# A change to a kernel

A Trainium2 kernel in Tile. Each change is traced through the code before it is run; then its result is given, and at the end why.

## The inputs

From the reference program:

~~~python
D_MODEL = 1024
BATCH = 1
SEQ = 256
DEPTH = 2
HEAD_DIM = 64
N_HEADS = D_MODEL // HEAD_DIM
N_KV_HEADS = 4
GROUP = N_HEADS // N_KV_HEADS
ROPE_THETA = 10000.0
RMS_EPS = 1e-6
NEG_INF = -1e30
POS_INF = 1e30
IDX_HEADS = 8
IDX_DIM = HEAD_DIM
DSA_TOPK = 256
DSA_Q_BLOCK = 128
CMP_LEN = 32
CMP_STRIDE = 16
CMP_HIDDEN = 256
SLC_LEN = 64
SLC_TOPN = 16
WINDOW = 512
NSA_Q_BLOCK = 64
N_NSA_BRANCH = 3
D_FF = 256 * ((8 * D_MODEL // 3 + 255) // 256)
N_EXPERTS = 8
TOP_K_EXPERTS = 2
D_FF_EXPERT = 7 * D_MODEL // 2
N_A_LAYERS = max(1, DEPTH // 2)
N_B_LAYERS = DEPTH - N_A_LAYERS
N_DENSE_LAYERS = (DEPTH + 1) // 2
N_MOE_LAYERS = DEPTH // 2
A_WIDTHS = (N_HEADS * HEAD_DIM, N_KV_HEADS * HEAD_DIM, N_KV_HEADS * HEAD_DIM, IDX_HEADS * IDX_DIM, IDX_DIM, IDX_HEADS)
A_IN = sum(A_WIDTHS)
B_IN = N_HEADS * HEAD_DIM + N_NSA_BRANCH * N_HEADS
KV_WIDTH = 2 * N_NSA_BRANCH * N_KV_HEADS * HEAD_DIM
kernel_name = 'yoco_dsa_nsa_adaln_moe_trunk'
F32 = jnp.float32
~~~

The reference program's inputs, by name, type and shape:

~~~text
x: float32 [1, 256, 1024]
c: float32 [1, 1024]
positions: int32 [1, 256]
attn_gain: float32 [2, 1024]
ffn_gain: float32 [2, 1024]
w_ada: float32 [2, 1024, 6144]
b_ada: float32 [2, 6144]
a_w_in: float32 [1, 1024, 2120]
a_w_out: float32 [1, 1024, 1024]
b_w_q: float32 [1, 1024, 1072]
b_w_out: float32 [1, 1024, 1024]
kv_gain: float32 [1024]
w_kv_ada: float32 [1024, 2048]
b_kv_ada: float32 [2048]
w_kv: float32 [1024, 1536]
cmp_pe_k: float32 [32, 64]
cmp_w1_k: float32 [2048, 256]
cmp_w2_k: float32 [256, 64]
cmp_pe_v: float32 [32, 64]
cmp_w1_v: float32 [2048, 256]
cmp_w2_v: float32 [256, 64]
ffn_w_gate: float32 [1, 1024, 2816]
ffn_w_up: float32 [1, 1024, 2816]
ffn_w_down: float32 [1, 2816, 1024]
moe_w_router: float32 [1, 1024, 8]
moe_w_gate: float32 [1, 8, 1024, 3584]
moe_w_up: float32 [1, 8, 1024, 3584]
moe_w_down: float32 [1, 8, 3584, 1024]
final_gain: float32 [1024]
~~~

## The kernel

This version passes the check below. Parts that the changes do not touch are left out, as marked.

~~~python
from contextlib import ExitStack
import numpy as np
import concourse.bass as bass
import concourse.tile as tile
from concourse import mybir
from concourse.masks import make_identity
from concourse._compat import with_exitstack
F32 = mybir.dt.float32
F32R = mybir.dt.float32r
BF16 = mybir.dt.bfloat16
I32 = mybir.dt.int32
U32 = mybir.dt.uint32
AF = mybir.ActivationFunctionType
ALU = mybir.AluOpType
AX = mybir.AxisListType
PSUM = bass.MemoryType.PSUM
D = 1024
SEQ = 256
NT = 2
NH = 16
NKV = 4
GRP = 4
HD = 64
IDXH = 8
TOPK = 64
NCMP = 15
DFF = 2816
NE = 8
DFFE = 3584
# ... lines 30 to 36 stand in the diff
    0x3c23d70a, 0x3bf5b9b0, 0x3bb8449c, 0x3b8a2e77, 0x3b4f3e38, 0x3b1b690d, 0x3ae91528, 0x3aaec98e,
    0x3a83126f, 0x3a44948c, 0x3a136a16, 0x39dd1725, 0x39a5cb60, 0x3978a815, 0x393a7753, 0x390bd472],
    dtype=np.uint32).view(np.float32).reshape(1, 32)
@with_exitstack
def trunk(ctx: ExitStack, tc: tile.TileContext, I, out, dbg=None):
    nc = tc.nc
    V, S, G, T = nc.vector, nc.scalar, nc.gpsimd, nc.tensor
    dbg = dbg or {}
    def dump(name, ap):
        if name in dbg:
            nc.sync.dma_start(dbg[name], ap)
    const = ctx.enter_context(tc.tile_pool(name="const", bufs=1))
    small = ctx.enter_context(tc.tile_pool(name="small", bufs=3))
    psum = ctx.enter_context(tc.tile_pool(name="ps", bufs=1, space=PSUM))
    hlp = ctx.enter_context(tc.tile_pool(name="hl", bufs=4))
    rawp = ctx.enter_context(tc.tile_pool(name="raw", bufs=8))
    xrp = ctx.enter_context(tc.tile_pool(name="xr", bufs=1))
    phA = ctx.enter_context(ExitStack())
    vec = phA.enter_context(tc.tile_pool(name="vec", bufs=1))
    up = phA.enter_context(tc.tile_pool(name="up", bufs=1))
    stAda = ExitStack()
    adap = stAda.enter_context(tc.tile_pool(name="ada", bufs=1))
    once, ring = [], [lambda: rawp.tile([128, 2048], F32, name="raw")]
    def raw_tile():
        if once:
            return once.pop(0)()
        ring.append(ring.pop(0))
        return ring[-1]()
    def ps_mm():
        return psum.tile([128, 512], F32, name="mm", bufs=4)
    def ps_tp():
        return psum.tile([128, 512], F32, name="tp", bufs=2)
    def ps_y():
        return psum.tile([128, 512], F32, name="y", bufs=2)
    ccol = const.tile([128, 8], F32, name="ccol")
    nc.sync.dma_start(ccol, I["c"].rearrange("o (p j) -> (o p) j", j=8))
    cact = const.tile([128, 8], F32, name="cact")
    S.activation(cact, ccol, AF.Silu)
    identF = const.tile([128, 128], F32, name="identF")
    make_identity(nc, identF)
    identB = const.tile([128, 128], BF16, name="identB")
    make_identity(nc, identB)
    onesF = const.tile([128, 128], F32, name="onesF")
    G.memset(onesF, 1.0)
# ... lines 81 to 88 left out
    x_src = I["x"].rearrange("o (t p) d -> p (o t) d", p=128)
    vrow = adap.tile([40, 128], F32, name="vrow")
    nc.scalar.dma_start(vrow[0:16], I["attn_gain"].rearrange("l (k p) -> (l k) p", p=128))
    nc.scalar.dma_start(vrow[16:32], I["ffn_gain"].rearrange("l (k p) -> (l k) p", p=128))
    nc.scalar.dma_start(vrow[32:40], I["kv_gain"].rearrange("(k p) -> k p", p=128))
    brow = adap.tile([112, 128], F32, name="brow")
    nc.scalar.dma_start(brow[0:96], I["b_ada"].rearrange("l (k p) -> (l k) p", p=128))
    nc.scalar.dma_start(brow[96:112], I["b_kv_ada"].rearrange("(k p) -> k p", p=128))
    prow = const.tile([2, 128], I32, name="prow")
    nc.scalar.dma_start(prow, I["positions"].rearrange("o (t p) -> (o t) p", p=128))
    invb = const.tile([128, 32], F32, name="invb")
    inv = I["inv_freq"]
    nc.scalar.dma_start(invb, bass.AP(tensor=inv.tensor, offset=inv.offset, ap=[[0, 128], [1, 32]]))
    cb = const.tile([128, 256], F32, name="cb")
    G.memset(cb, 0.0)
    G.affine_select(cb[:, 128:256], cb[:, 128:256], pattern=[[-1, 128]], compare_op=ALU.is_ge, fill=NEG,
                    base=0, channel_multiplier=1)
    cbB = const.tile([128, 256], BF16, name="cbB")
    V.tensor_copy(cbB, cb)
    tp = ps_tp()
    T.transpose(tp[:, 0:40], vrow, identF[:40, :40])
    gcol = const.tile([128, 40], F32, name="gcol")
    V.tensor_copy(gcol, tp[:, 0:40])
    tp = ps_tp()
    T.transpose(tp[:, 0:112], brow, identF[:112, :112])
# ... lines 114 to 116 left out
    def zero_of(dep):
        zero = small.tile([128, 1], F32, name="hold", bufs=6)
        V.tensor_scalar(zero.bitcast(I32), dep.bitcast(I32), 0, None, op0=ALU.bitwise_and)
# ... lines 120 to 122 left out
    def hold_ada(dep):
        act[0] = small.tile([128, 8], F32, name="act", bufs=2)
        V.tensor_scalar(act[0], cact, zero_of(dep), None, op0=ALU.add)
    def ada(pool, w, col):
        acc = pool.tile([128, 1024], F32, name="acc", bufs=2)
        wv = w.rearrange("(p j) n -> p j n", j=8)
        for j0 in range(0, 8, 2):
            r = raw_tile().rearrange("p (j n) -> p j n", j=2)
            nc.sync.dma_start(r, wv[:, j0:j0 + 2, col:col + 1024])
            for j in range(2):
                cj = act[0][:, j0 + j:j0 + j + 1]
                if j0 + j == 0:
                    V.tensor_scalar(acc, r[:, j], cj, None, op0=ALU.mult)
                else:
                    V.scalar_tensor_tensor(acc, r[:, j], cj, acc, op0=ALU.mult, op1=ALU.add)
            yield acc
    def cols(acc, n):
        p = ps_tp()
        for k in range(n // 128):
            T.matmul(p[:, k:k + 1], acc[:, k * 128:(k + 1) * 128], onesF[:, 0:1], start=True, stop=True)
        return p[:, 0:n // 128]
    def as_shift(dst, p, b0):
        V.tensor_tensor(dst, p, b0, op=ALU.add)
    def as_scale(dst, p, b0, g):
        V.scalar_tensor_tensor(dst, p, 1.0, b0, op0=ALU.add, op1=ALU.add)
        V.tensor_tensor(dst, dst, g, op=ALU.mult)
    def to_cols(dst, b0, gain=None):
        def end(acc):
            p = cols(acc, 1024)
            if gain is None:
                as_shift(dst, p, bcol[:, b0:b0 + 8])
            else:
                as_scale(dst, p, bcol[:, b0:b0 + 8], gcol[:, gain:gain + 8])
        return end
    def bias_rows(name, l, col, pool):
        dst = pool.tile([128, D], F32, name=name)
        b = I["b_ada"]
        nc.sync.dma_start(dst, bass.AP(tensor=b.tensor, offset=b.offset + l * 6 * D + col, ap=[[0, 128], [1, D]]))
        return dst
    def to_rows(dst):
        def end(acc):
            for n in range(2):
                c = slice(n * 512, (n + 1) * 512)
                p = ps_tp()
                T.matmul(p, onesF, acc[:, c], start=True, stop=True)
                V.tensor_tensor(dst[:, c], dst[:, c], p, op=ALU.add)
        return end
    ada_jobs = []
    def ada_job(pool, w, col, end):
        def steps():
# ... lines 173 to 175 left out
        ada_jobs.append(steps())
    def fill(n=1):
        while n > 0 and ada_jobs:
# ... lines 179 to 181 left out
            except StopIteration:
                ada_jobs.pop(0)
    def ada_row(pool, w, col, end, bufs):
        wv = w.rearrange("(p j) n -> p j n", j=8)
        for n in range(2):
            p = ps_y()
            for j0 in (0, 4):
                r = raw_tile().rearrange("p (j n) -> p j n", j=4)
                nc.sync.dma_start(r, wv[:, j0:j0 + 4, col + n * 512:col + (n + 1) * 512])
                for j in range(4):
                    T.matmul(p[32 * j:32 * j + 32, :], cz[:, j0 + j], r[:, j], start=(j0 == 0),
# ... lines 193 to 195 left out
            S.copy(row, p)
            end(row, n)
    def row_to_cols(dst, b0, gain=None):
        def end(row, n):
            ns = slice(n * 4, n * 4 + 4)
            b = bcol[:, b0 + n * 4:b0 + n * 4 + 4]
            p = cols(row, 512)
            if gain is None:
                as_shift(dst[:, ns], p, b)
            else:
                as_scale(dst[:, ns], p, b, gcol[:, gain + n * 4:gain + n * 4 + 4])
        return end
    def row_to_rows(dst):
        def end(row, n):
            p = ps_tp()
            T.matmul(p, onesF, row, start=True, stop=True)
            c = slice(n * 512, (n + 1) * 512)
            V.tensor_tensor(dst[:, c], dst[:, c], p, op=ALU.add)
        return end
    def ada_pe(pool, w, col, end, bufs=2):
        ada_jobs.append(ada_row(pool, w, col, end, bufs))
# ... lines 217 to 222 left out
    def new_stats(after=None):
        zero = small.tile([128, 1], F32, name="zero", bufs=2)
        if after is None:
            G.memset(zero, 0.0)
        else:
            V.tensor_scalar(zero.bitcast(I32), after.bitcast(I32), 0, None, op0=ALU.bitwise_and)
        S.activation(zero, zero, AF.Sqrt)
        stats.append((small.tile([128, NT, 2], F32, name="ss", bufs=2), zero))
    def stat(t, n):
        ss, zero = stats[-1]
        junk = small.tile([128, 512], BF16, name="junk", bufs=1)
        S.activation(junk, h[:, t, n * 512:(n + 1) * 512], AF.Square, bias=zero, accum_out=ss[:, t, n:n + 1])
    def rstd(t, rs):
        ss = stats[-1][0]
        V.tensor_tensor(rs, ss[:, t, 0:1], ss[:, t, 1:2], op=ALU.add)
        V.tensor_scalar(rs, rs, 1.0 / D, EPS, op0=ALU.mult, op1=ALU.add)
        S.activation(rs, rs, AF.Sqrt)
        V.reciprocal(rs, rs)
    def rms(n=0, jobs=False):
        xr = xrp.tile([128, 2048], F32, name="xr").rearrange("p (t d) -> p t d", t=NT)
        res = []
        for t in range(NT):
            rs = small.tile([128, 1], F32, name="rs", bufs=4)
            rstd(t, rs)
            V.tensor_scalar(xr[:, t], h[:, t], rs, None, op0=ALU.mult)
            res.append(xr[:, t])
# ... lines 249 to 253 left out
    def split(hi, lo, src, zero=None, zhi=None):
        if zhi is None:
            S.copy(hi, src)
        else:
            S.activation(hi, src, AF.Identity, bias=zhi)
        if zero is None:
            V.tensor_tensor(lo, src, hi.bitcast(F32), op=ALU.subtract)
        else:
            V.scalar_tensor_tensor(lo, src, zero, hi.bitcast(F32), op0=ALU.add, op1=ALU.subtract)
    def new_u():
        return up.tile([128, 8, SEQ], F32R, name="uh"), up.tile([128, 8, SEQ], F32R, name="ul")
    def mod_T(xn, Ac, Bc, u=None, kks=range(4)):
        uh, ul = u or new_u()
        for kk in kks:
            p = ps_tp()
            for i in range(2):
                k = kk * 2 + i
                for t in range(NT):
                    T.transpose(p[:, i * 256 + t * 128:i * 256 + (t + 1) * 128], xn[t][:, k * 128:(k + 1) * 128], identF)
            for i in range(2):
                k = kk * 2 + i
                pk = p[:, i * 256:(i + 1) * 256]
                u = small.tile([128, SEQ], F32, name="u", bufs=2)
# ... lines 277 to 280 left out
    def stream(src, K, n, fills=0):
        sv = src.rearrange("(k p) n -> p k n", p=128)
        step = min(K, 4 if 256 < n < 512 else 2048 // n)
        for k in range(0, K, step):
            kn = min(step, K - k)
            rv = raw_tile()[:, 0:kn * n].rearrange("p (k n) -> p k n", k=kn)
            nc.sync.dma_start(rv, sv[:, k:k + kn])
            fill(fills)
            yield k, kn, rv
    HLW = 1024
    def split_parts(rv, kk, n):
        step = max(1, HLW // n)
        for k in range(0, kk, step):
            kn = min(step, kk - k)
            wh = hlp.tile([128, HLW], F32R, name="wh")
            wl = hlp.tile([128, HLW], F32R, name="wl")
            whv = wh[:, 0:kn * n].rearrange("p (k n) -> p k n", k=kn)
            wlv = wl[:, 0:kn * n].rearrange("p (k n) -> p k n", k=kn)
            split(whv, wlv, rv[:, k:k + kn], *(wait.pop(0) if wait else ()))
            for i in range(kn):
                yield k + i, whv[:, i], wlv[:, i]
    def parts(src, K, n, fills=0):
        for k0, kk, rv in stream(src, K, n, fills):
            for k, wh, wl in split_parts(rv, kk, n):
                yield k0 + k, wh, wl
    def mm3(dst, xh, xl, wh, wl, start, stop):
        T.matmul(dst, xh, wh, start=start, stop=False)
        T.matmul(dst, xl, wh, start=False, stop=False)
        T.matmul(dst, xh, wl, start=False, stop=stop)
    def proj(uh, ul, src, n, K=8, fills=0, tail=0):
        pt = [ps_mm() for _ in range(NT)]
        held = []
        for k, wh, wl in parts(src, K, n, fills):
# ... lines 314 to 321 left out
    def rope(ps, t, nh, dst, pool, dup=False, w=512):
# ... lines 323 to 339 left out
    def transposes(srcs):
        p = ps_tp()
        for i, s in enumerate(srcs):
            T.transpose(p[:, i * 128:(i + 1) * 128], s, identF)
        return p
# ... lines 345 to 368 left out
    V.tensor_scalar(red, red, MAGIC, None, op0=ALU.add)
    V.tensor_scalar(red, red, MAGIC, None, op0=ALU.subtract)
# ... lines 371 to 388 left out
    for q in range(2):
        p = ps_y()
        for j0 in range(0, 8, 2):
            r = raw_tile().rearrange("p (i j n) -> p i j n", i=2, j=2)
            for i in range(2):
                c0 = 1024 * (1 - i) + q * 512
# ... lines 395 to 417 left out
        for (c0, n), pt in zip(IDXC, pts):
            src = w_in[q * 512:(q + 1) * 512, c0:c0 + n]
            for k, wh, wl in parts(src, 4, n):
                for t in range(NT):
                    s = slice(t * 128, (t + 1) * 128)
                    k8 = q * 4 + k
# ... lines 424 to 427 left out
    ap_ = stA.enter_context(tc.tile_pool(name="attA", bufs=1))
# ... lines 429 to 469 left out
    for t in range(NT):
        rk = ap_.tile([128, 512], F32, name="rq", bufs=3)
# ... lines 472 to 495 left out
    Af1, Bf1 = column("Af1"), column("Bf1")
# ... lines 497 to 500 left out
    for t in range(NT):
        nk = (t + 1) * 128
        ts = slice(t * 128, (t + 1) * 128)
        for gg in range(2):
            po = ps_y()
            for g in (gg * 2, gg * 2 + 1):
# ... lines 507 to 514 left out
                for i in range(2):
                    mx = small.tile([128, 2], F32, name="mx")
# ... lines 517 to 535 left out
            gs = slice(gg * 4, gg * 4 + 4)
# ... lines 537 to 548 left out
    def gated(pool, pg, pu, n, sgb=2):
        sg = pool.tile([128, 512], F32, name="sg", bufs=sgb)
        S.activation(sg[:, 0:n], pg[:, 0:n], AF.Silu)
        V.tensor_tensor(sg[:, 0:n], sg[:, 0:n], pu[:, 0:n], op=ALU.mult)
        return sg
    def hidden_T(th, tl, sg, n):
        p = transposes([sg[:, i * 128:(i + 1) * 128] for i in range(n // 128)])
        pv = p[:, 0:n].rearrange("p (i t) -> p i t", t=128)
        kb = n // 128
        S.copy(th[:, 0:kb], pv)
        V.tensor_tensor(tl[:, 0:kb], pv, th[:, 0:kb].bitcast(F32), op=ALU.subtract)
        return th, tl
    stF = ExitStack()
    fp = stF.enter_context(tc.tile_pool(name="ffn", bufs=1))
# ... lines 563 to 577 left out
    def ffn_down(blocks, ht, last=False):
        c0 = blocks[0][0]
# ... lines 580 to 584 left out
        if not ff:
            ff.append(fp.tile([128, 2048], F32, name="ff").rearrange("p (t d) -> p t d", t=NT))
        for nn in range(2):
            c = slice(nn * 512, (nn + 1) * 512)
            py = [ps_y() for _ in range(NT)]
            held = []
            for k, wh, wl in parts(wd[c0:c0 + kb * 128, nn * 512:(nn + 1) * 512], kb, 512, fills=1):
# ... lines 592 to 594 left out
                for t in range(NT):
                    for k_, wh_, wl_ in held:
                        th, tl = ht[k_ // 4][t]
# ... lines 598 to 607 left out
    pend, ht = [], []
    for c0, n in chunks:
        pg = proj(uh, ul, wg[:, c0:c0 + n], n, fills=1)
        for b in pend[len(ht):]:
            ht.append(ffn_T(b))
        pu = proj(uh, ul, wu[:, c0:c0 + n], n, fills=1)
        cur = (c0, n, [gated(fp, pg[t], pu[t], n, 6) for t in range(NT)])
        if len(pend) == 2:
            ffn_down(pend, ht)
            pend, ht = [], []
# ... lines 618 to 626 left out
    bp = stB.enter_context(tc.tile_pool(name="attB", bufs=1))
    stC = ExitStack()
    cmp_ = stC.enter_context(tc.tile_pool(name="cmpB", bufs=1))
# ... lines 630 to 642 left out
    gf1 = bias_rows("gf1", 1, 5120, const)
# ... lines 644 to 663 left out
    for t in range(NT):
        rk = bp.tile([128, 512], F32, name="rq", bufs=2)
        rope(pt[t][:, 0:256], t, 4, rk, bp, dup=True)
        rv = bp.tile([128, 512], F32, name="rq", bufs=2)
        S.copy(rv.rearrange("p (n u d) -> p n u d", n=4, u=2),
               pt[t][:, 256:512].rearrange("p (n d) -> p n d", d=HD)[:, :, None, :].to_broadcast([128, 4, 2, HD]))
        for kt, src in zip(KT2, (rk, rv)):
# ... lines 671 to 677 left out
    for br in range(2):
        pt = proj(kh, kl, w_kv[:, (br + 1) * 512:(br + 2) * 512], 512, fills=1)
        for t in range(NT):
            rk = bp.tile([128, 512], F32, name="rq", bufs=2)
            rope(pt[t][:, 0:256], t, 4, rk, bp, dup=True)
            S.copy(vB[:, t, br], pt[t][:, 256:512])
            p = transposes([rk[:, i * 128:(i + 1) * 128] for i in range(4)])
            S.copy(kT[:, :, br, t * 128:(t + 1) * 128], p.rearrange("p (i t) -> p i t", i=4))
    Xs = []
    for kt, sfx in zip(KT2, "kv"):
        X = cmp_.tile([128, 16, NKV, NCMP], F32, name="X", bufs=2)
        pe_ = peT[sfx]
        for a in range(2):
            src = kt[:, :, 16 * a:16 * a + 240].rearrange("p g (n b u) -> p b g n u", n=15, b=8)
            for b in range(8):
                V.tensor_scalar(X[:, a * 8 + b], src[:, b, :, :, 0], pe_[:, a * 8 + b:a * 8 + b + 1], None, op0=ALU.add)
        Xs.append(X)
    ph = ps_mm()
    w1s = [stream(I["cmp_w1_" + sfx], 16, 256, fills=1) for sfx in "kv"]
    for pieces in zip(*w1s):
        j0, jn, _ = pieces[0]
        for j in range(j0, j0 + jn):
            for i, (X, (_, _, rv)) in enumerate(zip(Xs, pieces)):
                T.matmul(ph[64 * i:64 * i + 60, 0:256], X[:, j].rearrange("p g n -> p (g n)"), rv[:, j - j0],
# ... lines 702 to 708 left out
    for i, hr in enumerate(hid):
        p = ps_tp()
        ident = identF[64 * i:64 * i + 60, 64 * i:64 * i + 60]
        for cbk in range(2):
            T.transpose(p[:, cbk * 64:cbk * 64 + 60], hr[:, cbk * 128:(cbk + 1) * 128], ident)
# ... lines 714 to 717 left out
        hidT.append(hd)
    p = ps_tp()
    for cbk in range(2):
        T.matmul(p[:, 0:128], w2k[:, cbk].rearrange("p u d -> p (u d)"), hidT[0][:, cbk].rearrange("p g n -> p (g n)"),
# ... lines 722 to 727 left out
    p = ps_tp()
    for g in range(NKV):
        for cbk in range(2):
            hv = cmp_.tile([128, 4, 32], F32, name="hv", bufs=2)
            V.tensor_copy(hv, hidT[1][:, cbk, None, g, :].to_broadcast([128, 4, 32]))
            T.matmul(p[:, g * 64:(g + 1) * 64], hv.rearrange("p i n -> p (i n)"), w2v[:, cbk], start=(cbk == 0),
                     stop=(cbk == 1))
    for hi in range(4):
        rows = slice(hi * 32, hi * 32 + 32)
        V.tensor_copy(VCP[rows, :, hi // 2, (hi % 2) * 64:(hi % 2 + 1) * 64],
                      p[rows, 0:256].rearrange("p (g d) -> p g d", g=4))
    dump("vcp", VCP.rearrange("p g j m -> p (g j) m"))
    stC.close()
    cp = stB.enter_context(tc.tile_pool(name="cp", bufs=1))
    w_q = I["b_w_q"][0]
    sg = bp.tile([128, NT, NH, 3], F32, name="sgate")
# ... lines 744 to 747 left out
    for t in range(NT):
        G.affine_select(cbias[:, t], cbias[:, t], pattern=[[-16, NCMP]], compare_op=ALU.is_ge, fill=NEG,
                        base=t * 128 - 31, channel_multiplier=1)
    G.affine_select(valid[:, 0:1], valid[:, 0:1], pattern=[[0, 1]], compare_op=ALU.is_ge, fill=0.0, base=-31,
                    channel_multiplier=1)
    pcT = cp.tile([128, NKV, SEQ], F32, name="pcT")
    def compressed(gg, t, ps):
        ts = slice(t * 128, (t + 1) * 128)
        rs_ = slice(gg * 4, gg * 4 + 4)
        pp = [ps()[:, 0:60].rearrange("p (r n) -> p r n", r=4) for _ in range(2)]
        for r in range(4):
            pr = gg * 4 + r
            for i in range(2):
                hs = slice(i * 64, (i + 1) * 64)
                T.matmul(pp[i][:, r], qT[hs, pr, ts], kcT[hs, pr // 2], start=True, stop=True)
        s = cp.tile([128, 2, 4, NCMP], F32, name="scmp", bufs=2)
        for i in range(2):
            V.tensor_tensor(s[:, i], pp[i], cbias[:, t, None, :].to_broadcast([128, 4, NCMP]), op=ALU.add)
        sv = s.rearrange("p i r n -> p (i r) n")
        mx = small.tile([128, 8], F32, name="mx16", bufs=2)
        V.tensor_reduce(mx, sv, axis=AX.X, op=ALU.max)
        V.tensor_tensor(sv, sv, mx[:, :, None].to_broadcast([128, 8, NCMP]), op=ALU.subtract)
        S.activation(sv, sv, AF.Exp)
        sm = small.tile([128, 8], F32, name="sm16", bufs=2)
        V.tensor_reduce(sm, sv, axis=AX.X, op=ALU.add)
        rs = small.tile([128, 8], F32, name="rs16", bufs=2)
        V.reciprocal(rs, sm)
        rsv = rs.rearrange("p (i r) -> p i r", i=2)
        V.scalar_tensor_tensor(rsv, rsv, valid[:, t:t + 1],
                               sg[:, t].rearrange("p (r i) b -> p i r b", i=2)[:, :, rs_, 0], op0=ALU.mult, op1=ALU.mult)
        pc = cp.tile([128, 8, 32], F32, name="pc", bufs=2)
        G.memset(pc, 0.0)
        V.tensor_tensor(pc.rearrange("p (r i) n -> p i r n", i=2)[:, :, :, 0:15], s,
                        rsv[:, :, :, None].to_broadcast([128, 2, 4, NCMP]), op=ALU.mult)
        yield
        p = transposes([pc[:, g * 4:(g + 1) * 4].rearrange("p i n -> p (i n)") for g in range(2)])
        S.copy(pcT[:, gg * 2:gg * 2 + 2, ts], p[:, 0:256].rearrange("p (g q) -> p g q", g=2))
    for c0, n, nh in ((768, 304, 4), (0, 512, 8), (512, 256, 4)):
        pt = proj(uh, ul, w_q[:, c0:c0 + n], n, fills=1)
        for t in range(NT):
            if n == 304:
                gx = small.tile([128, 48], F32, name="gx")
                S.activation(gx, pt[t][:, 256:304], AF.Exp, scale=-1.0)
                V.tensor_scalar(gx, gx, 1.0, None, op0=ALU.add)
                V.reciprocal(sg[:, t].rearrange("p h b -> p (h b)"), gx)
# ... lines 793 to 795 left out
            S.activation(qT[:, c0 // 128:c0 // 128 + nh // 2, t * 128:(t + 1) * 128],
                         p[:, 0:nh * HD].rearrange("p (i t) -> p i t", t=128), AF.Copy, scale=0.125)
        if c0 == 0:
            first = compressed(0, 0, ps_y)
            next(first)
    next(first, None)
    ada_pe(bp, w_ada[1], 5120, row_to_rows(gf1), 1)
    drain()
    oh, ol = new_o(up)
    for gg in range(2):
        for t in range(NT):
            nk = (t + 1) * 128
            kbs = t + 1
            ts = slice(t * 128, (t + 1) * 128)
            po = ps_y()
            cnext = iter(()) if gg and t else compressed(gg or t, 1 - t, ps_mm)
            for g in (gg * 2, gg * 2 + 1):
                next(cnext, None)
                for j in range(2):
                    pr = g * 2 + j
                    c = ((g % 2) * 2 + j) * 128
                    pp = [ps_mm()[:, 0:2 * nk].rearrange("p (b k) -> p b k", b=2) for _ in range(2)]
                    for i in range(2):
                        hs = slice(i * 64, (i + 1) * 64)
                        T.matmul(pp[i], qT[hs, pr, ts], kT[hs, g, :, 0:nk], start=True, stop=False)
                    for i in range(2):
                        T.matmul(pp[i][:, :, nk - 128:nk], identB, cbB[:, None, 128:256].to_broadcast([128, 2, 128]),
                                 start=False, stop=True)
                    T.matmul(po[:, c:c + 128], VCP[:, g, j], pcT[:, g, ts], start=True, stop=False)
                    for i in range(2):
                        hd = pr * 2 + i
                        mx = small.tile([128, 2], F32, name="mx")
                        V.tensor_reduce(mx, pp[i], axis=AX.X, op=ALU.max, negate=True)
                        pe = cp.tile([128, 2, SEQ], F32, name="pe", bufs=3)
                        sm = small.tile([128, 2], F32, name="sm")
                        for b in range(2):
                            S.activation(pe[:, b, 0:nk], pp[i][:, b], AF.Exp, bias=mx[:, b:b + 1], accum_out=sm[:, b:b + 1])
                        rs = small.tile([128, 2], F32, name="rs2")
                        V.reciprocal(rs, sm)
                        V.tensor_tensor(rs, rs, sg[:, t, hd, 1:3], op=ALU.mult)
                        for b in range(2):
                            V.tensor_scalar(pe[:, b, 0:nk], pe[:, b, 0:nk], rs[:, b:b + 1], None, op0=ALU.mult)
                        p = transposes([pe[:, b, kb * 128:(kb + 1) * 128] for b in range(2) for kb in range(kbs)])
                        pT = cp.tile([128, 512], F32, name="pT", bufs=3)
                        S.copy(pT[:, 0:2 * nk], p[:, 0:2 * nk])
                        for b in range(2):
                            for kb in range(kbs):
                                o = (b * kbs + kb) * 128
                                T.matmul(po[i * 64:(i + 1) * 64, c:c + 128], vB[:, kb, b, g * 64:(g + 1) * 64],
                                         pT[:, o:o + 128], start=False, stop=(b == 1 and kb == t))
            pov = po.rearrange("p (i q) -> p i q", i=4)
            gs = slice(gg * 4, gg * 4 + 4)
            S.copy(oh[:, gs, ts], pov)
            V.tensor_tensor(ol[:, gs, ts], pov, oh[:, gs, ts].bitcast(F32), op=ALU.subtract)
    stB.close()
    raw2 = ctx.enter_context(tc.tile_pool(name="raw2", bufs=2, side="right"))
    mq = ctx.enter_context(tc.tile_pool(name="moeq", bufs=1, side="right"))
# ... lines 853 to 855 left out
    stP = ExitStack()
    pre = stP.enter_context(tc.tile_pool(name="pre", bufs=1, side="right"))
    xh = mq.tile([128, NT, D], F32R, name="xh")
    xl = mq.tile([128, NT, D], F32R, name="xl")
    io = mq.tile([128, 256], F32, name="iota")
    G.iota(io, pattern=[[1, 256]], base=1, channel_multiplier=0, allow_small_or_imprecise_dtypes=True)
    tri = mq.tile([128, 128], F32, name="tri")
    G.memset(tri, 1.0)
    G.affine_select(tri, tri, pattern=[[1, 128]], compare_op=ALU.is_ge, fill=0.0, base=0, channel_multiplier=-1)
    hT = pre.tile([128, 8, SEQ], F32, name="hT")
    rs = mq.tile([128, NT], F32, name="rsr")
    sel = mq.tile([128, NT, NE], F32, name="sel")
    gate = mq.tile([128, NT, NE], F32, name="egate")
    rk = mq.tile([128, NT, NE], F32, name="rk")
    lgp = [ps_y() for _ in range(NT)]
    pick2 = []
    def router(n):
        for t in range(NT):
            for k in range(n * 4, n * 4 + 4):
                T.matmul(lgp[t][:, 0:NE], hT[:, k, t * 128:(t + 1) * 128], wr[:, k], start=(k == 0), stop=(k == 7))
    def turned(t, n):
        ts = slice(t * 128, (t + 1) * 128)
        p = transposes([h[:, t, (n * 4 + i) * 128:(n * 4 + i + 1) * 128] for i in range(4)])
        (V.tensor_copy if t else S.copy)(hT[:, n * 4:n * 4 + 4, ts], p.rearrange("p (i q) -> p i q", i=4))
    def choose(t):
        lg = mq.tile([128, NE], F32, name="lg", bufs=2)
        V.scalar_tensor_tensor(lg, lgp[t][:, 0:NE], rs[:, t:t + 1], wrb, op0=ALU.mult, op1=ALU.add)
        if "lg" in dbg:
            nc.sync.dma_start(dbg["lg"][:, t], lg)
        m8 = small.tile([128, 8], F32, name="m8")
        V.max(m8, lg)
        ix = small.tile([128, 8], U32, name="ix")
        V.max_index(ix, m8, lg)
        ixf = small.tile([128, 2], F32, name="ixf")
        V.tensor_scalar(ixf, ix[:, 0:2], 1.0, None, op0=ALU.add)
        m0 = small.tile([128, NE], F32, name="m0")
        m1_ = small.tile([128, NE], F32, name="m1")
        V.tensor_scalar(m0, io[:, 0:NE], ixf[:, 0:1], None, op0=ALU.is_equal)
        V.tensor_scalar(m1_, io[:, 0:NE], ixf[:, 1:2], None, op0=ALU.is_equal)
        V.tensor_tensor(sel[:, t], m0, m1_, op=ALU.add)
        pick2.append((m8, m0, m1_))
        p = ps_tp()
        T.matmul(p[:, 0:NE], tri, sel[:, t], start=True, stop=(t == 0))
        if t == 1:
            T.matmul(p[:, 0:NE], onesF, sel[:, 0], start=False, stop=True)
        V.tensor_tensor(rk[:, t], p[:, 0:NE], sel[:, t], op=ALU.mult)
    new_stats(sm[:, 0:1])
    for n in range(2):
        pt = proj(oh, ol, I["b_w_out"][0][:, n * 512:(n + 1) * 512], 512, tail=4 * n)
        for t in range(NT):
            residual(pt[t], ga1, t, n)
            turned(t, n)
            if n == 1:
                rstd(t, rs[:, t:t + 1])
                S.activation(xh[:, t], h[:, t], AF.Copy, scale=rs[:, t:t + 1])
        router(n)
    first = zero_of(rs[:, 1:2])
    for t in range(NT):
        choose(t)
    def low():
        for t in range(NT):
            r = rs[:, t:t + 1]
            if t == 1:
                r = mq.tile([128, 1], F32, name="rs2")
                V.tensor_scalar(r, rs[:, t:t + 1], zero_of(rk[:, 1, 0:1]), None, op0=ALU.add)
            V.scalar_tensor_tensor(xl[:, t], h[:, t], r, xh[:, t].bitcast(F32), op0=ALU.mult, op1=ALU.subtract)
# ... lines 922 to 933 stand in the diff
            w = small.tile([128, 4], F32, name="w4")
            V.scalar_tensor_tensor(w[:, 0:1], m8[:, 1:2], zero, m8[:, 0:1], op0=ALU.add, op1=ALU.subtract)
            S.activation(w[:, 1:2], w[:, 0:1], AF.Exp)
            V.tensor_scalar(w[:, 0:1], w[:, 1:2], 1.0, None, op0=ALU.add)
            V.reciprocal(w[:, 2:3], w[:, 0:1])
# ... lines 939 to 970 stand in the diff
            for i in range(2):
                k = kk * 2 + i
# ... lines 973 to 1015 stand in the diff
    def late_room():
# ... lines 1017 to 1088 stand in the diff
        rstd(t, rs[:, t:t + 1])
    fgb = wide()[:, 0:1024]
# ... lines 1091 to 1098 stand in the diff
    o_dst = out.rearrange("o (t p) d -> p (o t) d", p=128)
    for n in range(2):
        c = slice(n * 512, (n + 1) * 512)
        for t in range(NT):
            V.scalar_tensor_tensor(h[:, t, c], h[:, t, c], rs[:, t:t + 1], fgb[:, c], op0=ALU.mult, op1=ALU.mult)
            nc.sync.dma_start(o_dst[:, t, c], h[:, t, c])
_INS = ['x', 'c', 'positions', 'attn_gain', 'ffn_gain', 'w_ada', 'b_ada', 'a_w_in', 'a_w_out', 'b_w_q', 'b_w_out',
        'kv_gain', 'w_kv_ada', 'b_kv_ada', 'w_kv', 'cmp_pe_k', 'cmp_w1_k', 'cmp_w2_k', 'cmp_pe_v', 'cmp_w1_v',
        'cmp_w2_v', 'ffn_w_gate', 'ffn_w_up', 'ffn_w_down', 'moe_w_router', 'moe_w_gate', 'moe_w_up', 'moe_w_down',
        'final_gain']
def kernel(**inputs):
    import concourse.bacc as bacc
    from concourse.bass_utils import run_bass_kernel_spmd
    nc = bacc.Bacc("TRN2", target_bir_lowering=False, num_devices=1)
    arrays, aps = {}, {}
    for name in _INS + ["inv_freq"]:
        a = INV_FREQ if name == "inv_freq" else np.ascontiguousarray(inputs[name])
        arrays["in_" + name] = a
        aps[name] = nc.dram_tensor("in_" + name, a.shape, mybir.dt.from_np(a.dtype), kind="ExternalInput").ap()
    out = nc.dram_tensor("out_0", (1, SEQ, D), F32, kind="ExternalOutput").ap()
    with tile.TileContext(nc) as tc:
        trunk(tc, aps, out)
    r = run_bass_kernel_spmd(nc, [arrays], core_ids=[0])
    return r.results[0]["out_0"]
~~~

## The check

Each version is built for the chip and then run in the instruction-level simulator with its race detector on. The run must end, and the outputs must be finite and agree with the reference within bounds. A version can fail by a data race, a semaphore race, a deadlock, NaN or inf, wrong values, a read of memory that it has not written, or a refusal by the build. The simulator fills memory that was never written with NaN and refuses most reads of bytes that still belong to an earlier tile. Tile gives a tile its slot at its first write; tiles of one tag take their slots in the order in which the code first writes them, while other ready work may be reordered; a deadlock over slots is found when the kernel is built. The race detector takes semaphore waits and drains, with what follows from them, as order. Queue order serves between TensorE's matmuls and transposes, except in the row-tile case below; on another engine it does not order a compute instruction's write after an earlier compute instruction's read, whatever the distance. It also counts as data races, when nothing orders them, two engines on one PSUM bank and 32-partition quadrant, reads included; two matmuls from different row tiles of one tiling mode into one bank and quadrant; and two Pool instructions in which different Q7 cores both read or both write the same 16 partitions, the cores being counted from each operand's start partition. A wait on an engine's compute instruction covers its earlier compute instructions. Most reads of SBUF or PSUM bytes last written under another tensor's name are refused, padding included.

## Change 1, to the kernel above

~~~diff
--- before.py
+++ after.py
@@ -30,7 +30,6 @@
 EPS = 1e-6
 NEG = -1e30
 SENT = -3e38
-CAP = 128
 INV_FREQ = np.array([
     0x3f800000, 0x3f3ff911, 0x3f0ff59a, 0x3ed7e89b, 0x3ea1e89b, 0x3e72d423, 0x3e361887, 0x3e088d77,
     0x3dcccccd, 0x3d99940d, 0x3d6655c2, 0x3d2cba15, 0x3d0186e3, 0x3cc2434f, 0x3c91ad39, 0x3c5a7bf2,
@@ -922,12 +921,12 @@
         hold((first, None), *[(zero_of(xl[:, 1, 0:1]), first)] * 3)
     dump("h2", h)
     phA.close()
+    stP.close()
     mp = ctx.enter_context(tc.tile_pool(name="moe", bufs=1))
     main, wide = ring[0], lambda: raw2.tile([128, 2048], F32, name="raw")
     once[:] = [main] * 2 + [lambda: raw3.tile([128, 2048], F32, name="raw")] + [main] * 6 + [wide] * 2 \
         + [lambda: xrp.tile([128, 2048], F32, name="xr"), lambda: latep.tile([128, 2048], F32, name="late")]
     ring[:] = [main] * 8 + [wide] * 2
-    stP.close()
     def gates(dep):
         zero = zero_of(dep)
         for t, (m8, m0, m1_) in enumerate(pick2):
@@ -939,32 +938,89 @@
             V.tensor_tensor(w[:, 3:4], w[:, 1:2], w[:, 2:3], op=ALU.mult)
             V.tensor_scalar(m0, m0, w[:, 2:3], None, op0=ALU.mult)
             V.scalar_tensor_tensor(gate[:, t], m1_, w[:, 3:4], m0, op0=ALU.mult, op1=ALU.add)
+    SLOTS = [128] * 4 + [64] * 4
+    ORDER = [0, 4, 1, 5, 2, 6, 3, 7]
+    rkS = mq.tile([128, NT, NE], F32, name="rkS")
+    gateS = mq.tile([128, NT, NE], F32, name="gateS")
+    place, over = {0: 0}, []
+    def rank():
+        p = ps_tp()
+        for t in range(NT):
+            T.matmul(p[:, 0:NE], onesF, sel[:, t], start=(t == 0), stop=(t == 1))
+        cnt = mp.tile([128, NE], F32, name="cnt", bufs=1)
+        V.tensor_copy(cnt, p[:, 0:NE])
+        key = mp.tile([128, NE], F32, name="key", bufs=1)
+        V.scalar_tensor_tensor(key, cnt, 8.0, io[:, 0:NE], op0=ALU.mult, op1=ALU.subtract)
+        V.tensor_scalar(key[:, 0:1], key[:, 0:1], 1e5, None, op0=ALU.add)
+        k8 = mp.tile([128, 8], F32, name="k8", bufs=1)
+        V.max(k8, key)
+        ix = mq.tile([128, 8], U32, name="place")
+        V.max_index(ix, k8, key)
+        ixf = mp.tile([128, NE], F32, name="ixp", bufs=1)
+        V.tensor_scalar(ixf, ix, 1.0, None, op0=ALU.add)
+        one = mp.tile([128, NE, NE], F32, name="one", bufs=1)
+        V.tensor_tensor(one, io[:, None, 0:NE].to_broadcast([128, NE, NE]),
+                        ixf[:, :, None].to_broadcast([128, NE, NE]), op=ALU.is_equal)
+        cS = mp.tile([128, NE], F32, name="cS", bufs=1)
+        for dst, src in ((cS, cnt), *[(d[:, t], x[:, t]) for d, x in ((rkS, rk), (gateS, gate)) for t in range(NT)]):
+            w = mp.tile([128, NE, NE], F32, name="byplace", bufs=2)
+            V.tensor_tensor(w, one, src[:, None, :].to_broadcast([128, NE, NE]), op=ALU.mult)
+            V.tensor_reduce(dst, w, axis=AX.X, op=ALU.add)
+        mx = mp.tile([128, 2], F32, name="cmax", bufs=1)
+        V.tensor_reduce(mx, cS.rearrange("p (u r) -> p u r", u=2), axis=AX.X, op=ALU.max)
+        V.tensor_scalar(mx[:, 1:2], mx[:, 1:2], 64.0, mx[:, 0:1], op0=ALU.add, op1=ALU.max)
+        cint = mq.tile([128, 1], I32, name="cint")
+        V.tensor_copy(cint, mx[:, 1:2])
+        over.append(cint)
+        return ix.bitcast(I32)
     def count():
-        p = ps_tp()
-        for t in range(NT):
-            T.matmul(p[:, 0:NE], onesF, sel[:, t], start=(t == 0), stop=(t == 1))
-        cmax = small.tile([128, 1], F32, name="cmax")
-        V.tensor_reduce(cmax, p[:, 0:NE], axis=AX.X, op=ALU.max)
-        cint = small.tile([128, 1], I32, name="cint")
-        V.tensor_copy(cint, cmax)
-        return nc.values_load(cint[0:1, 0:1], min_val=0, max_val=SEQ,
-                              skip_runtime_bounds_check_because="a count of 256 tokens")
-    turn_of = [0]
-    def slot_inputs():
-        i = turn_of[0] % 3
+        return nc.values_load(over[0][0:1, 0:1], min_val=0, max_val=512,
+                              skip_runtime_bounds_check_because="counts of 256 tokens")
+    def expert_of(r, ix):
+        if r not in place:
+            place[r] = nc.values_load(ix[0:1, r:r + 1], engines=(mybir.EngineType.SP,), min_val=0, max_val=NE - 1,
+                                      skip_runtime_bounds_check_because="an index among 8")
+    def weights(w, r):
+        e = place[r]
+        if isinstance(e, int):
+            return I[w][0, e]
+        return I[w][0][bass.ds(e, 1)].rearrange("o k n -> (o k) n")
+    turn_of = [0, 0]
+    def heavy_inputs():
         turn_of[0] += 1
-        e = xrp.tile([128, 2048], F32, name="xr") if i == 2 else mp.tile([128, 2048], F32, name=f"e{i}")
+        e = mp.tile([128, 2048], F32, name=f"e{turn_of[0] % 2}")
         return [e[:, j * 1024:(j + 1) * 1024].bitcast(F32R).rearrange("p (k c) -> p k c", k=8) for j in range(2)]
+    light_room = []
+    def light_part(i):
+        if not light_room:
+            light_room.append(xrp.tile([128, 2048], F32, name="xr"))
+            gfx = light_part(2)
+            V.tensor_copy(gfx[0:64], gf1[0:64, 0:512])
+            V.tensor_copy(gfx[64:128], gf1[64:128, 512:1024])
+        return light_room[0][:, i * 512:(i + 1) * 512]
+    def light_inputs():
+        turn_of[1] += 1
+        return light_part(turn_of[1] % 2).rearrange("p (k c) -> p k c", k=8)
     CHS = [(c, min(1024, DFFE - c)) for c in range(0, DFFE, 1024)]
     hid_pool, late = [], []
-    def pick(pair, base, got):
-        P = mp.tile([128, NT, 2, CAP], F32R, name="P", bufs=2)
-        for i in range(2):
-            for t in range(NT):
-                V.tensor_scalar(P[:, t, i], io[:, base:base + CAP], rk[:, t, pair * 2 + i:pair * 2 + i + 1], None,
+    def pick(heavy, light, ranks, bases, got):
+        P = mp.tile([128, NT, 256], F32R, name="P", bufs=2)
+        for t in range(NT):
+            if heavy is not None:
+                b = bases[heavy]
+                V.tensor_scalar(P[:, t, 0:128], io[:, b:b + 128], ranks[:, t, heavy:heavy + 1], None, op0=ALU.is_equal)
+            if light is not None:
+                b = bases[light]
+                V.tensor_scalar(P[:, t, 128:256].rearrange("p (u c) -> p u c", u=2),
+                                io[:, None, b:b + 64].to_broadcast([128, 2, 64]), ranks[:, t, light:light + 1], None,
                                 op0=ALU.is_equal)
-        ehl = [slot_inputs() for _ in range(2)]
-        got[pair] = P, ehl
+        if heavy is not None:
+            eh, el = heavy_inputs()
+            got[heavy] = P[:, :, 0:128], (eh, el)
+        if light is not None:
+            ex = light_inputs()
+            got[light] = P[:, :, 128:256], ex
+        a, z = 0 if heavy is not None else 128, 128 if light is None else 192
         for kk in range(4):
             yield
             p = ps_tp()
@@ -973,43 +1029,57 @@
                 n = 0
                 for xx in (xh, xl):
                     for t in range(NT):
-                        T.matmul(p[:, i * 256:(i + 1) * 256], xx[:, t, k * 128:(k + 1) * 128],
-                                 P[:, t].rearrange("p i c -> p (i c)"), start=(n == 0), stop=(n == 3))
+                        T.matmul(p[:, i * 256 + a:i * 256 + z], xx[:, t, k * 128:(k + 1) * 128], P[:, t, a:z],
+                                 start=(n == 0), stop=(n == 3))
                         n += 1
-                u = small.tile([128, SEQ], F32, name="u", bufs=2)
-                pk = p[:, i * 256:(i + 1) * 256]
-                a, b = Af1[:, k:k + 1], Bf1[:, k:k + 1]
-                if i == 0:
-                    S.activation(u, pk, AF.Identity, bias=b, scale=a)
-                else:
-                    V.tensor_scalar(u, pk, a, b, op0=ALU.mult, op1=ALU.add)
-                for q in range(2):
-                    qs = slice(q * CAP, (q + 1) * CAP)
-                    split(ehl[q][0][:, k], ehl[q][1][:, k], u[:, qs])
-    def hidden(e, c0, n, eh, el, between):
+            for i in range(2):
+                k = kk * 2 + i
+                c, b = Af1[:, k:k + 1], Bf1[:, k:k + 1]
+                if heavy is not None:
+                    u = small.tile([128, SEQ], F32, name="u", bufs=2)[:, 0:128]
+                    pk = p[:, i * 256:i * 256 + 128]
+                    if i == 0:
+                        S.activation(u, pk, AF.Identity, bias=b, scale=c)
+                    else:
+                        V.tensor_scalar(u, pk, c, b, op0=ALU.mult, op1=ALU.add)
+                    split(eh[:, k], el[:, k], u)
+                if light is not None:
+                    V.tensor_scalar(ex[:, k], p[:, i * 256 + 128:i * 256 + 192], c, b, op0=ALU.mult, op1=ALU.add)
+    def hidden(r, c0, n, x, between):
         pgu = []
         for w in ("moe_w_gate", "moe_w_up"):
-            pz = [ps_mm() for _ in range(n // 512)]
-            for k, wh, wl in parts(I[w][0, e][:, c0:c0 + n], 8, n):
-                for i, p in enumerate(pz):
-                    cs = slice(i * 512, (i + 1) * 512)
-                    mm3(p, eh[:, k], el[:, k], wh[:, cs], wl[:, cs], k == 0, k == 7)
-                if k % 2 and between:
-                    between.pop(0)()
+            src = weights(w, r)[:, c0:c0 + n]
+            if SLOTS[r] == 128:
+                pz = [ps_mm() for _ in range(n // 512)]
+                for k, wh, wl in parts(src, 8, n):
+                    for i, p in enumerate(pz):
+                        cs = slice(i * 512, (i + 1) * 512)
+                        mm3(p, x[0][:, k], x[1][:, k], wh[:, cs], wl[:, cs], k == 0, k == 7)
+                    if k % 2 and between:
+                        between.pop(0)()
+            else:
+                pz = [ps_mm()]
+                for k0, kn, rv in stream(src, 8, n):
+                    for k in range(k0, k0 + kn):
+                        for i in range(2):
+                            T.matmul(pz[0][64 * i:64 * i + 64, 0:n // 2], x[:, k], rv[:, k - k0, i * n // 2:(i + 1) * n // 2],
+                                     start=(k == 0), stop=(k == 7))
+                        if k % 2 and between:
+                            between.pop(0)()
             pgu.append(pz)
         if not hid_pool:
             st3.close()
             hid_pool.append(ctx.enter_context(tc.tile_pool(name="hid", bufs=1, side="right")))
-        return [gated(hid_pool[0], pg, pu, 512) for pg, pu in zip(*pgu)]
-    def slots(e, P):
+        return [gated(hid_pool[0], pg, pu, 512 if SLOTS[r] == 128 else n // 2) for pg, pu in zip(*pgu)]
+    def slots(r, P):
         PT = hid_pool[0].tile([128, NT, 128], F32R, name="PT", bufs=2)
         p = ps_tp()
         for t in range(NT):
-            T.transpose(p[:, t * 128:(t + 1) * 128], P[:, t, e % 2].bitcast(F32), identF)
+            T.transpose(p[:, t * 128:(t + 1) * 128], P[:, t].bitcast(F32), identF)
         S.copy(PT, p[:, 0:256].rearrange("p (t q) -> p t q", t=NT))
         p = ps_tp()
         for t in range(NT):
-            T.matmul(p[:, 0:1], P[:, t, e % 2].bitcast(F32), gate[:, t, e:e + 1], start=(t == 0), stop=(t == 1))
+            T.matmul(p[:, 0:1], P[:, t].bitcast(F32), gateS[:, t, r:r + 1], start=(t == 0), stop=(t == 1))
         gs = small.tile([128, 1], F32, name="gs", bufs=4)
         V.tensor_copy(gs, p[:, 0:1])
         return PT, gs
@@ -1017,72 +1087,97 @@
         if not late:
             late.append(latep.tile([128, 2048], F32, name="late"))
         return late[0]
-    def down(e, c0, n, tt, py):
-        for k, wh, wl in parts(I["moe_w_down"][0, e][c0:c0 + n], n // 128, 1024):
-            th, tl = tt[k // 4]
-            for nn in range(2):
-                cs = slice(nn * 512, (nn + 1) * 512)
-                mm3(py[nn], th[:, k % 4], tl[:, k % 4], wh[:, cs], wl[:, cs], c0 + k == 0, c0 + k * 128 + 128 == DFFE)
-    def back(py, PT, gs, last):
+    def turned_hidden(r, sg, n):
+        if SLOTS[r] == 128:
+            return hidden_T(*[hid_pool[0].tile([128, 4, 128], F32R, name=x, bufs=2) for x in ("th", "tl")], sg, 512)
+        p = transposes([sg[:, i * 128:(i + 1) * 128] for i in range(n // 256)])
+        lh = hid_pool[0].tile([128, 4, 128], F32, name="lh", tag="th", bufs=2)
+        S.copy(lh[:, 0:n // 256], p[:, 0:n // 2].rearrange("p (i t) -> p i t", t=128))
+        return lh
+    def down(r, c0, n, tt, py):
+        src = weights("moe_w_down", r)[c0:c0 + n]
+        if SLOTS[r] == 128:
+            for k, wh, wl in parts(src, n // 128, 1024):
+                th, tl = tt[k // 4]
+                for nn in range(2):
+                    cs = slice(nn * 512, (nn + 1) * 512)
+                    mm3(py[nn], th[:, k % 4], tl[:, k % 4], wh[:, cs], wl[:, cs], c0 + k == 0,
+                        c0 + k * 128 + 128 == DFFE)
+            return
+        for k0, kn, rv in stream(src, n // 128, 1024):
+            for k in range(k0, k0 + kn):
+                i, j = divmod(k, n // 256)
+                for nn in range(2):
+                    T.matmul(py[0][64 * nn:64 * nn + 64], tt[0][:, j, 64 * i:64 * i + 64],
+                             rv[:, k - k0, nn * 512:(nn + 1) * 512], start=(c0 + k == 0), stop=(c0 + k * 128 + 128 == DFFE))
+    def back(r, py, PT, gs, last):
+        light = SLOTS[r] == 64
         for nn in range(2):
             c = slice(nn * 512, (nn + 1) * 512)
-            yh, yl = (late_room()[:, i * 512:(i + 1) * 512].bitcast(F32R) for i in range(2))
-            V.scalar_tensor_tensor(py[nn], py[nn], gs, gf1[:, c], op0=ALU.mult, op1=ALU.mult)
-            split(yh, yl, py[nn])
+            rows = slice(64 * nn, 64 * nn + 64) if light else slice(0, 128)
+            if not (light and nn):
+                yh, yl = (late_room()[:, i * 512:(i + 1) * 512].bitcast(F32R) for i in range(2))
+                V.scalar_tensor_tensor(py[nn], py[nn], gs, light_part(2) if light else gf1[:, c], op0=ALU.mult, op1=ALU.mult)
+                split(yh, yl, py[nn])
             yield
             for t in range(NT):
                 p = ps_tp()
-                T.matmul(p, PT[:, t], yh, start=True, stop=False)
-                T.matmul(p, PT[:, t], yl, start=False, stop=True)
+                T.matmul(p, PT[rows, t], yh[rows], start=True, stop=False)
+                T.matmul(p, PT[rows, t], yl[rows], start=False, stop=True)
                 V.tensor_tensor(h[:, t, c], h[:, t, c], p, op=ALU.add)
                 if last:
                     stat(t, nn)
-    def experts(base, begin):
+    def experts(bases, first):
         got, at, py, ht = {}, {}, {}, {}
-        steps = pick(0, base, got)
+        steps = pick(0, None, rk if first else rkS, bases, got)
         next(steps)
-        if base == 0:
+        if first:
             low()
         for _ in steps:
             pass
-        begin(got[0][1][1][1][:, 7, 0:1])
+        if first:
+            gates(got[0][1][1][:, 7, 0:1])
+            ix = rank()
         nxt = iter(())
         between = []
-        def finish(e, c0, n):
+        def finish(r, c0, n):
             if c0 == 0:
-                py[e] = [ps_y() for _ in range(2)]
-            down(e, c0, n, ht.pop((e, c0)), py[e])
+                py[r] = [ps_y() for _ in range(SLOTS[r] // 64)]
+            down(r, c0, n, ht.pop((r, c0)), py[r])
         prev = None
-        for e in range(NE):
-            P, ehl = got[e // 2]
-            if e % 2 and e + 1 < NE:
-                nxt = pick(e // 2 + 1, base, got)
+        for at_, r in enumerate(ORDER):
+            if at_ % 2 == 0:
+                light, heavy = (*ORDER[at_ + 1:at_ + 3], None)[0:2]
+                nxt = pick(heavy, light, rkS, bases, got)
+            P, x = got[r]
             for c0, n in CHS:
-                sg = hidden(e, c0, n, *ehl[e % 2], between)
+                sg = hidden(r, c0, n, x, between)
                 while between:
                     between.pop(0)()
-                for _ in range(2):
+                for _ in range(2 if c0 else 0):
                     next(nxt, None)
                 if c0 == 0:
-                    at[e] = slots(e, P)
+                    at[r] = slots(r, P)
+                    if first:
+                        for q in ORDER[at_ + 1:at_ + 2]:
+                            expert_of(q, ix)
                 if prev is not None:
                     finish(*prev)
                     if prev[1] + prev[2] == DFFE:
-                        steps = back(py[prev[0]], *at[prev[0]], False)
+                        steps = back(prev[0], py[prev[0]], *at[prev[0]], False)
                         next(steps)
                         between += [lambda: None, lambda: next(steps), lambda: next(steps, None)]
-                prev = e, c0, n
-                def turn(i, key=prev[:2], sg=sg):
-                    tt = [hid_pool[0].tile([128, 4, 128], F32R, name=n, bufs=2) for n in ("th", "tl")]
-                    ht.setdefault(key, []).append(hidden_T(*tt, sg[i], 512))
+                prev = r, c0, n
+                def turn(i, key=prev, sg=sg):
+                    ht.setdefault(key[:2], []).append(turned_hidden(key[0], sg[i], key[2]))
                 between[0:0] = [lambda i=i, turn=turn: turn(i) for i in range(len(sg))]
         new_stats(sg[-1][:, 0:1])
         while between:
             between.pop(0)()
         finish(*prev)
-        for _ in back(py[NE - 1], *at[NE - 1], True):
+        for _ in back(prev[0], py[prev[0]], *at[prev[0]], True):
             pass
-    experts(0, gates)
+    experts([0] * NE, True)
     most = count()
     rs = small.tile([128, NT], F32, name="rsf", bufs=1)
     for t in range(NT):
@@ -1091,8 +1186,8 @@
     ring[:] = [main]
     fg = I["final_gain"]
     nc.sync.dma_start(fgb, bass.AP(tensor=fg.tensor, offset=fg.offset, ap=[[0, 128], [1, D]]))
-    with tc.If(most > CAP):
-        experts(CAP, lambda dep: None)
+    with tc.If(most > 128):
+        experts(SLOTS, False)
         for t in range(NT):
             rstd(t, rs[:, t:t + 1])
     dump("h3", h)
~~~

### Trace

1. Hunks in order.
- `CAP` goes; literals 128 and 64 take its place.
- `stP.close()` moves above the opening of `mp`.
- New `rank()` uses one `tp` bank, small `mp` tiles, and `rkS`, `gateS`, `place`, `cint` in `mq`.
- `weights`/`expert_of` index expert weights through an SP register.
- `heavy_inputs` alternates e1/e0. `light_inputs` uses quarters of one `xr` tile, with quarter 2 holding `gfx`.
- `pick` builds P as [128, 2, 256]: a heavy half and a doubled light half.
- `hidden`, `down` and `back` gain light branches in fp32 on 64-column tiles, and `turned_hidden` one in fp32.
- `experts` walks `ORDER`; the overflow test becomes `most > 128`.

2. Does the sort give a permutation? `key = cnt*8 - io` with io = 1..8, so keys are distinct even for equal counts. Expert 0 gets +1e5 and takes place 0, matching `place = {0: 0}`. The largest key is about 102047, exact in fp32. `max`/`max_index` give indices 0..7; `ixf` adds 1, and `one[place, e]` compares it with io, which starts at 1. The X reduction runs over e, so `dst` is by place. `gates` runs before `rank`, so `gate` is complete when `gateS` is formed, and `rk` comes from `choose`.

3. Do two passes cover every token? Heavy: ranks 1..128, then `io[:, 128:256]`, up to 256. Light: 1..64, then 65..128 only. Can a light place hold more than 128? Selections total 512. Place 4 is the fourth largest of experts 1..7, so four experts hold at least its count, and 4c ≤ 512 gives c ≤ 128. The trigger is max(light+64, heavy) > 128, which is exactly light > 64 or heavy > 128. The largest value is 320, under `max_val=512`.

4. `pick`'s supply. At `at_`=0 the slice gives light 4, heavy 1; at 2, 5 and 2; at 6, `(7, None)`, so a=128, z=192. The generator needs five `next` calls: P, then four kk. Three chunks with c0>0 give six, so `got[4]` is complete before `at_`=1. In the opening pick, light is None, and P columns 128:256 are neither written nor read (z=128, and `got[0]` holds 0:128). P has two slots: the third P, in place 1, needs P#1, whose last reader is `slots(0)` in place 0. The two column groups of p run one after another, so the second `start` cannot hurt the first's finished sums.

5. Is `xr` double-claimed? `once` holds 13 entries, with `xr` the twelfth. A 1024-wide hidden pulls 4 tiles per matrix, 8 in all; the second chunk takes number 12 as its fourth gate tile. `light_part` is first called after that hidden, at c0=1024, so raw `xr` is first written earlier and is freed by its splits. After that one tile object holds quarters 0, 1 and 2; quarter 2 is written in both halves, [0:64] and [64:128], before any `back`. Quarter 3 is never read. `light_inputs` goes 1, 0, 1, 0, each rewrite within a tracked tile.

6. Heavy inputs: turns 1..4 give e1, e0, e1, e0. Heavy 2's e1 is written during place 1's expert (at_=2), when expert 0's hidden is over. Pass two begins with e1 again, last read by place 2. No cycle appears.

7. Light hidden by hand. n=1024: matmul i=0 writes partitions 0..63, columns 0:512; i=1 writes 64..127. K is 128 in both, so the row tile is the same and the quadrants differ; the zero region is per quadrant on the Trainium skill's PSUM page, so two open groups do not clear each other. Last chunk n=512: half-width 256, `gated` 256, two transposes. In `down`, `divmod(k, 4)` gives hidden i*512+j*128 = 128k; with n=512, `divmod(k, 2)` gives i*256+j*128 = 128k. All lh blocks read have been written. `start` is true only at c0=0, k=0; `stop` at 3072+3*128+128=3584.

8. `back` for a light expert. P's light half is doubled, so PT rows 0..63 and 64..127 hold the same selection and `gs` covers 128 partitions. py[0] rows 0..63 carry output columns 0:512, rows 64..127 carry 512:1024, matching `gfx`. The matmuls use K=64 from row tile 0, then 64. Could two row tiles meet in one bank without order? Both matmuls into one p share their row tile. The next use of that `tp` slot waits for the VectorE add, which itself waited for the earlier matmuls. So queue order alone is not relied on. Both operands start at the same partition; the Trainium skill's TensorE page requires tile position to match operand start, and 64 is legal.

9. Generator counts: light `back` yields twice, so the opening `next`, the unguarded `next(steps)` and the last `next(steps, None)` fit. `py[r]` has one bank for light; index nn=1 is skipped by `if not (light and nn)`. py of the next expert is allocated in `finish` at its first chunk, after `between` has been drained by the `while`, so two `y` banks suffice.

10. `lh` shares tag "th" with F32R tiles of equal size. A heavy chunk uses two, a light one one; each is read by `finish` before the following turns. Sg, with two slots, is turned within the next hidden, before its `gated`. PT and gs: two live at most, against 2 and 4 buffers.

11. Are dtypes consistent? Light matmuls pair F32 with F32 (`ex` with raw, `lh` with raw). Heavy pairs F32R with F32R. `back` pairs PT F32R with the F32R bitcast. VectorE has at most one PSUM tensor input in each new instruction; `light_part(2)` and `gf1` are SBUF. Both inputs of each tensor pair start at partition 0.

12. Register path: `expert_of` runs after `slots` of the preceding expert, so `place[q]` exists before its `weights`. It is loaded only on SP, and the weight DMAs are `nc.sync`. The SP load waits on `rank`, which depends only on earlier work and the first pick, so nothing loops back. How the builder lowers `bass.ds` followed by a rearrange, and how many SP registers stay live, is not visible; seven are kept through the `If`.

13. Space: `mp` grows by under 1 KiB, `mq` by under 0.25 KiB. The total cannot be formed, since lines 853 to 855 are left out. The earlier `stP.close()` frees hT (8 KiB) before `mp` opens; its last readers are the router matmuls, and the slots are freed through their releases.

14. `wait` still holds four entries, consumed by expert 0's first four splits, since place 0 is heavy. `gates` receives `el[:, 7, 0:1]`, written by `pick`'s last kk. The second pass calls neither `low` nor `rank`, reads `rkS`, and redoes `new_stats` and `stat` for the final sums.

15. Weighing: no fault was followed to a failure. The riskiest new access is the row-64 half of `PT[rows, t]` into a recycled `tp` bank, closed by `V.tensor_tensor(h[:, t, c], h[:, t, c], p, op=ALU.add)`, through which slot reuse is ordered. What remains open is the register-indexed DMA and about 1 KiB of space, both build matters. The forecast is a pass.

Verdict before the run: it passes the check (chance of passing: 77 in 100).

### Result

The version passed the check. It also gave the right result on a Trainium2 chip.

## Why change 1 passed

A near version deadlocked:

~~~text
DeadlockException: Deadlock detected!
Tile xr_5815 (needed by I-5816, InstDMACopy from kernel.py::286) is waiting for a slot of tag 'xr' (without tag= or offset=, a tile's tag is its name) of pool 'xr' (bufs=1); all of that tag's slots are held by xr_5694.
Tile P_8637 (needed by I-8638, InstTensorScalarPtr from kernel.py::1011) is waiting for a slot of tag 'P' (without tag= or offset=, a tile's tag is its name) of pool 'moe' (bufs=2); all of that tag's slots are held by P_5688, P_7149.
[cut]
~~~

From that version to this one:

~~~diff
--- before.py
+++ after.py
@@ -1155,5 +1155,5 @@
                 while between:
                     between.pop(0)()
-                for _ in range(2):
+                for _ in range(2 if c0 else 0):
                     next(nxt, None)
                 if c0 == 0:
~~~

The easiest break is the single `xr` slot (bufs=1), which two tiles claim: the twelfth entry of `once`, a raw weight tile, and `light_room`'s tile, whose `gfx` quarter is read until the last light `back`. The raw tile must therefore be written first.

Each 1024-wide `hidden` draws 4 raw tiles per matrix, 8 in all, so number 12 is the fourth gate tile of the chunk at c0=1024. `for _ in range(2 if c0 else 0):` delays the first `next(nxt, None)`, and with it `light_inputs`, until after that `hidden`. The raw tile is released once its splits have read it, and the light tile then takes the slot.

The near version's `range(2)` ran `pick` at c0=0, after only 8 raw tiles. The light tile, by its order xr_5694, took the slot first, and the DMA I-5816 waited for xr_5815. Later light work needs weights streamed behind that DMA, so xr_5694 is never released. The wait of P_8637 on P_5688 and P_7149 is likely downstream of this.

The deciding rule comes from the check's statement: a tile gets its slot at its first write, and tiles of one tag are first written in code order. The message names the slot's holder and its waiter.

The trace in hindsight. Step 5 decided it: it counted `xr` as entry 12 of 13 and placed the first `light_part` call after the c0=1024 `hidden`, which is what the near version reversed.

Step 3 is false in one number: "The largest value is 320". By its own bound light counts reach at most 128, so light+64 is at most 192; heavy counts reach 256, so the maximum is 256. The trigger and `max_val=512` still hold. Step 1 also counts `back` among the light branches in fp32 on 64-column tiles; its light matmuls are F32R with 64 rows and 128 columns, as `PT[rows, t]` and `yh[rows]` show, and steps 8 and 11 treat them so.

Step 14's four `wait` entries rest partly on `hold`, whose body is left out. Steps 12 and 13 left register lowering and the space total open; the passing build settles both.

To carry over. When a long-lived tile shares a one-slot tag with a streamed tile, count the stream's draws and check that the streamed tile is written first in code order, especially where a generator decides when the long-lived tile is first written.
